# A change to a kernel

A Trainium2 kernel in raw Bass. Each change is traced through the code before it is run; then its result is given, and at the end why.

## The inputs

From the reference program:

~~~python
D_MODEL = 2048
BATCH = 1
SEQ = 256
DEPTH = 1
DEC_BATCH = 8
DEC_SEQ = 1
PAST_LEN = 2048
PAGE_SIZE = 128
MIX_WIDTH = D_MODEL
GLA_WIDTH = MIX_WIDTH // 2
RWKV_WIDTH = MIX_WIDTH - GLA_WIDTH
GLA_HEADS = 4
GLA_DV = GLA_WIDTH // GLA_HEADS
GLA_DK = GLA_DV // 2
GLA_KEY_WIDTH = GLA_HEADS * GLA_DK
GLA_GATE_RANK = 16
GLA_GATE_NORMALIZER = 16.0
GLA_CHUNK = 64
RWKV_HEAD = 64
RWKV_HEADS = RWKV_WIDTH // RWKV_HEAD
RWKV_W_RANK = 64
RWKV_A_RANK = 64
RWKV_G_RANK = 128
GLA_SPLITS = (GLA_KEY_WIDTH, GLA_KEY_WIDTH, GLA_WIDTH, GLA_GATE_RANK, GLA_WIDTH)
RWKV_SPLITS = (RWKV_WIDTH, RWKV_W_RANK, RWKV_WIDTH, RWKV_WIDTH, RWKV_A_RANK, RWKV_G_RANK)
GLA_COLS = sum(GLA_SPLITS)
RWKV_COLS = sum(RWKV_SPLITS)
IN_COLS = GLA_COLS + RWKV_COLS
N_GROUPS = 4
EXPERTS_PER_GROUP = 8
TOP_K_IN_GROUP = 2
EXPERT_FF = 512
NORM_EPS = 1e-6
GLA_NORM_EPS = 1e-5
RWKV_GN_EPS = 64e-5
kernel_name = 'hymba_gla_rwkv7_hmoe_adaln'
~~~

The reference program's inputs, by name, type and shape:

~~~text
x_prompt: float32 [1, 256, 2048]
x_sample: float32 [8, 1, 2048]
state_gla: float32 [1, 8, 4, 128, 256]
state_rwkv: float32 [1, 8, 16, 64, 64]
state_shift: float32 [1, 8, 3328]
c_prompt: float32 [1, 2048]
c_sample: float32 [8, 2048]
w_ada: float32 [1, 2048, 12288]
b_ada: float32 [1, 12288]
norm_mix: float32 [1, 2048]
norm_ffn: float32 [1, 2048]
w_in: float32 [1, 2048, 6416]
gla_gate_w2: float32 [1, 16, 512]
gla_gate_b: float32 [1, 512]
gla_norm: float32 [1, 256]
rwkv_mu: float32 [1, 3328]
rwkv_w0: float32 [1, 1024]
rwkv_w2: float32 [1, 64, 1024]
rwkv_a0: float32 [1, 1024]
rwkv_a2: float32 [1, 64, 1024]
rwkv_g2: float32 [1, 128, 1024]
rwkv_k_k: float32 [1, 1024]
rwkv_k_a: float32 [1, 1024]
rwkv_r_k: float32 [1, 16, 64]
rwkv_gn_w: float32 [1, 1024]
rwkv_gn_b: float32 [1, 1024]
w_out: float32 [1, 2048, 2048]
w_router_group: float32 [1, 2048, 4]
w_router_expert: float32 [1, 2048, 32]
w_exp_gate: float32 [1, 4, 8, 2048, 512]
w_exp_up: float32 [1, 4, 8, 2048, 512]
w_exp_down: float32 [1, 4, 8, 512, 2048]
norm_final: float32 [2048]
w_ada_final: float32 [2048, 4096]
b_ada_final: float32 [4096]
~~~

## The kernel

This version passes the check below. Parts that the changes do not touch are left out, as marked.

~~~python
from contextlib import ExitStack
import numpy as np
import concourse.bass as bass
from concourse import mybir
F32 = mybir.dt.float32
F32R = mybir.dt.float32r
I32 = mybir.dt.int32
ALU = mybir.AluOpType
ACT = mybir.ActivationFunctionType
AX = mybir.AxisListType
P = 128
D = 2048
KD = D // P
NP_ = 256
NS = 8
NT = NP_ + NS
TC = NP_ // P
COND = 1 + NS
CPAD = 32
BANK = 512
# ... lines 21 to 37 left out
EPS, GLA_EPS, GN_EPS = 1e-6, 1e-5, 64e-5
# ... lines 39 to 44 left out
M_SH1, M_SC1, M_GT1, M_SH2, M_SC2, M_GT2, M_SHF, M_SCF = range(8)
def hymba_layer(nc, x_prompt, x_sample, state_gla, state_rwkv, state_shift, c_prompt, c_sample,
# ... lines 47 to 50 left out
                y_prompt, y_sample, sg_prompt, sr_prompt, ss_prompt, sg_sample, sr_sample, ss_sample, scratch):
    ctx = ExitStack()
    with ctx:
        sems = {}
        def S(name):
            if name not in sems:
                sems[name] = ctx.enter_context(nc.semaphore(name))
            return sems[name]
# ... lines 59 to 73 stand in the diff
                if name in steps.split():
                    return S(sem), steps.split().index(name) + 1
            raise KeyError(name)
        def sb(name, cols, rows=P, dt=F32):
            return ctx.enter_context(nc.sbuf_tensor(name, [rows, cols], dt))
        sizes = (("ring", (MOE_SLOTS - 1) * RING + KD * NT), ("ht", KD * NT), ("g2", 1024), ("pj", NTILE * NT))
        with ExitStack() as parts:
            ring_r, ht_r, g2_r, pj_r = (parts.enter_context(nc.sbuf_tensor(f"{name}_parts", [P, cols], F32R))
                                  for name, cols in sizes)
        ring, ht_flat, g2, pj_flat = (sb(name, cols) for name, cols in sizes)
        ta = ring[:, MIX_SLOTS * RING:MOE_SLOTS * RING]
        tb = ring[:, 2 * RING:MIX_SLOTS * RING]
        xt_flat = sb("xt", KD * NT)
        xt = xt_flat[:].rearrange("p (k n) -> p k n", n=NT)
        ht = ht_flat[:].rearrange("p (k n) -> p k n", n=NT)
        pj = pj_flat[:].rearrange("p (k n) -> p k n", n=NT)
        mod = sb("mod", 8 * KD * COND)[:].rearrange("p (s k n) -> p s k n", s=8, n=COND)
        vecs = sb("vecs", V_END)
        ident = sb("ident", P)
        ones = sb("ones", P)
# ... lines 94 to 100 left out
        misc = sb("misc", 1040)
# ... lines 102 to 106 left out
        gscale = sb("gscale", KD * COND)[:].rearrange("p (k n) -> p k n", n=COND)
# ... lines 108 to 110 left out
        pb = [ctx.enter_context(nc.psum_tensor(f"pb{i}", [P, BANK], F32)) for i in range(8)]
# ... lines 112 to 180 left out
        SI = 8
# ... lines 182 to 197 left out
        h_tok = room(TC * D).rearrange("p (c k r) -> p c k r", c=TC, r=P)
        xg = room(KD * P).rearrange("p (k s) -> p k s", s=P)
# ... lines 200 to 205 left out
        y_hi, y_lo = (pj_r[:, at[0] + i * D:at[0] + (i + 1) * D] for i in range(2))
        hs_tok = xg.rearrange("p k s -> p (k s)")[0:NS].rearrange("p (k r) -> p k r", r=P)
# ... lines 208 to 211 left out
        assert at[0] + 2 * D <= NTILE * NT
        pwt = g2_r[:, 0:NT]
        h2s = misc[:, 0:KD * NS].rearrange("p (k n) -> p k n", n=NS)
        slot_no = misc[:, 128:256].rearrange("p (a s) -> p a s", a=2)
        own_slot = misc[0:NS, 256:384]
        own_w = comb[:, TC, :]
        eight = misc[:, 384:392]
        acc_s = misc[:, 392:520].rearrange("p (k n) -> p k n", n=NS)
# ... lines 220 to 229 stand in the diff
            return mem[:, s * RING:(s + 1) * RING].rearrange("p (k c) -> p k c", c=256)[:, :, m * P:(m + 1) * P]
        def ada_src(sec):
            return (w_ada[0, :, sec * D:(sec + 1) * D] if sec < 6 else
                    w_ada_final[:, (sec - 6) * D:(sec - 5) * D]).rearrange("(k p) c -> p k c", p=P)
        x_again = pj_flat[:, TK7 * NT:TK7 * NT + TC * D].rearrange("p (c d) -> p c d", d=D)
        x_kept = mod[:, M_SCF, :, 1:COND]
# ... lines 236 to 246 left out
        def early_slot(j):
            return pj_flat[:, EARLY_AT[j % 3]:EARLY_AT[j % 3] + D]
# ... lines 249 to 262 left out
        def levels(flat, size):
            v = flat.rearrange("p (b n) -> p b n", n=size)
            return v, v[:, :, size // 2 - 1:size // 2].to_broadcast([P, GLA_H * NP_ // size, size])
# ... lines 266 to 277 left out
        EARLY_PER_TILE = (0, 1, 2, 1, 2, 1, 2, 1, 2, 2, 2, 1, 2, 2, 1, 2, 2, 1, 2, 2, 1)
        GROUPS = [slice(c * CH, (c + 1) * CH) for c in range(NCH)] + [slice(NP_, NT)]
        def gn_step(n, i):
            last = NCH - 1
# ... lines 282 to 295 stand in the diff
        R2_SLOTS = (1, 2, 0)
        OUT_SLOTS = (0, 1, 2, 3)
        LEVELS = 8
        @block.sync
        def _(sp):
            def ada_load(sec):
                src = ada_src(sec)
                for i in range(8):
# ... lines 304 to 306 left out
                    sp.dma_start(slot(s).rearrange("p (k c) -> p k c", c=D), src[:, 2 * i:2 * i + 2, :])\
                        .then_inc(S(f"ring_full{s}"), 16)
            sp.dma_start(c_row[0:1, :], c_prompt).then_inc(S("c_in"), 16)
            sp.dma_start(c_row[1:COND, :], c_sample).then_inc(S("c_in"), 16)
# ... lines 311 to 368 left out
            def out_load(i):
# ... lines 370 to 372 left out
                elif s == 3:
                    sp.wait_ge(S("rs_out"), 16 * RD // SI)
                    sp.wait_ge(S("ys_row"), RD // SI)
                    sp.wait_ge(*once("sr_ps"))
# ... lines 377 to 383 left out
            sp.wait_ge(*once("sr_ps"))
            sp.wait_ge(S("ck_s"), 2 * NCH)
            def expert_load(pair, step, freed=None):
                for q in range(2):
# ... lines 388 to 400 left out
                    sp.dma_start(slot(s).rearrange("p (k f) -> p k f", f=src.shape[2]), src)\
# ... lines 402 to 409 left out
            sp.wait_ge(*once("cap_ready"))
# ... lines 411 to 416 left out
            for b in (0, 1, 2, 3, 4, 5, 6, 7):
                if b in END_DVE:
                    sp.wait_ge(S("yo_d"), END_DVE.index(b) + 1)
                else:
                    sp.wait_ge(S("yo_p"), END_ACT.index(b) + 1)
                cols = slice((b // 2) * BANK, (b // 2 + 1) * BANK)
# ... lines 423 to 429 stand in the diff
            link = Chain(pool, "consts")
            link(pool.memset(ident[:], 0.0))
            link(pool.memset(bones[:], 0.0))
            link(pool.memset(ones[:], 1.0))
# ... lines 434 to 437 left out
            link(pool.affine_select(out=ident[:], in_=ident[:], compare_op=ALU.not_equal, fill=1.0, base=0,
                                    pattern=[[-1, P]], channel_multiplier=1))
            link(pool.affine_select(out=mstrict[:], in_=ones[:], compare_op=ALU.is_gt, fill=0.0, base=0,
                                    pattern=[[1, P]], channel_multiplier=-1))
            for h in range(2):
                r = slice(RD * h, RD * h + RD)
# ... lines 444 to 451 left out
            pool.dma_start(gl_w, w_in[0, :, D:D + GATE_RANK].rearrange("(k p) c -> p k c", p=P)).then_inc(S("shift_in"), 16)
# ... lines 453 to 492 left out
            pool.tensor_copy(gla_to.rearrange("p (h d) -> p h d", d=P),
                             ident[0:GLA_H, 0:GLA_H].unsqueeze(2).to_broadcast([GLA_H, GLA_H, P])).then_inc(S("consts"), 1)
# ... lines 495 to 498 left out
            for first, last in ((0, 7), (7, 14), (14, 16)):
                at = (pj_flat[:, TWA * NT:TWA * NT + 252], pj_flat[:, TGL * NT:TGL * NT + 252], rstd[:, 0:72])[first // 7]
                at = at.rearrange("p (k c) -> p k c", c=NG + NEXP)
                rows = slice(first * P, last * P)
# ... lines 503 to 527 left out
            for n in range(RD // SI):
                rows = slice(n * SI, (n + 1) * SI)
# ... lines 530 to 542 left out
                pool.dma_start(state_out[:, rows, :], s_).then_inc(S("rs_out"), 16)
                rs_link(pool.tensor_tensor(rt, s_, over_i(vr), ALU.mult))
                sum_keys(rt)
                pool.tensor_copy(y_row[:, rows].unsqueeze(2), rt[:, :, 0:1]).then_inc(S("ys_row"), 1)
# ... lines 547 to 559 left out
            def out_weight_lo(t):
                pool.wait_ge(S("w_hi"), IN_TILES + t + 1)
                s, m = out_slot(t // 2), t % 2
                pool.tensor_tensor(weight_tile(ring_r, s, m), weight_tile(ring, s, m), w_hi[:, m].bitcast(F32),
# ... lines 564 to 573 left out
            rlink(pool.tensor_copy(own_slot.rearrange("p (a s) -> p a s", a=2)[:, :, 0:NS], ident[0:NS, 0:NS].unsqueeze(1).to_broadcast([NS, 2, NS])))
            for k in range(KD):
# ... lines 576 to 580 left out
                pool.tensor_tensor(u_mid[k % 2][:, NP_:NT], xt[:, k, NP_:NT], gscale[:, k, 1:COND], ALU.mult)\
                    .then_inc(S("um_pool"), 1)
                if k < KD - 1:
                    pool.wait_ge(S("sq_mid"), k + 1)
                    if k == 0:
                        pool.tensor_copy(sq_acc, sq_mid[0]).then_inc(S("sq_acc"), 1)
                    else:
# ... lines 588 to 597 stand in the diff
                pool.tensor_tensor(dst, dst, row, ALU.add).then_inc(S("yo_p"), 1)
        @block.scalar
        def _(act):
            act.wait_ge(S("c_in"), 32)
# ... lines 602 to 604 left out
            rows = [[b_ada[0], b_ada_final],
# ... lines 606 to 611 left out
            for g, group in enumerate(rows):
                at = 0
                for v in group:
# ... lines 615 to 619 left out
                    else:
                        n = v.shape[0] // P
# ... lines 622 to 629 left out
            def root(n):
                act.wait_ge(S("ms_sum"), n)
                act.activation(rstd, rstd, ACT.Sqrt).then_inc(S("rms_root"), 1)
            def ada(sec):
# ... lines 634 to 638 left out
                act.copy(early_row if sec in (2, 3) else ada_row[:], pb[7][:]).then_inc(S("ada_evac"), 1)
            for k in range(KD):
                act.wait_ge(S("xT_ps"), k + 1)
                act.copy(xt[:, k, :], pb[2 + k % 4][:, 0:NT]).then_inc(S("xT_evac"), 1)
# ... lines 643 to 648 left out
            def upper(q):
                for k in range(4 * q, 4 * q + 4):
                    act.activation(ht[:, k, 0:NP_], ht[:, k, 0:NP_], ACT.Identity, bias=mod[:, M_SH1, k, 0:1],
                                   scale=gscale[:, k, 0:1]).then_inc(S("h_act"), 1)
            def hi(q):
                act.copy(ht_hi[:, 4 * q:4 * q + 4, :], ht[:, 4 * q:4 * q + 4, :]).then_inc(S("h_hi"), 1)
            def weight_hi(t):
# ... lines 656 to 659 left out
                act.copy(w_hi[:, t % 2], weight_tile(ring, in_slot(t), t % 2)).then_inc(S("w_hi"), 1)
            def evac(t):
                act.wait_ge(S("in_ps"), t + 1)
                src, d = pb[t % 2][:, 0:NT], IN_DEST[t]
                if t >= GLA_TILES:
                    act.activation(pj[:, d, :], src, ACT.Identity, scale=om_mu[:, d - TR:d - TR + 1])
                    act.copy(so_raw[:, d - TR, :], src[:, NP_ - 1:NT]).then_inc(S("ev_a"), 1)
# ... lines 667 to 674 left out
            def level_exp(l):
                act.wait_ge(S("lv_d"), l + 1)
                link(act.activation(e_flat, e_flat, ACT.Abs))
                act.activation(e_flat, e_flat, ACT.Exp, scale=-1.0).then_inc(S("lv_e"), 1)
# ... lines 679 to 691 left out
            act.copy(gl_hi, gl_w).then_inc(once("gl_hi")[0], 1)
# ... lines 693 to 725 left out
            def v_out(i):
                act.wait_ge(S("vt_ps"), i + 1)
                act.copy(v_tok[:, i // 2, (i % 2) * BANK:(i % 2 + 1) * BANK], pb[6][:]).then_inc(S("vt_evac"), 1)
# ... lines 729 to 755 left out
            act.copy(k_row, pb[2][0:NS, :]).then_inc(once("ks_evac")[0], 1)
# ... lines 757 to 788 left out
            def rate_out(first, n):
                for i in range(first, first + n):
                    t = i % 8
                    act.wait_ge(S("rs_ps"), i + 1)
                    dst, at = ((t0, V_W0), (rb, V_A0))[i // 8]
# ... lines 794 to 824 left out
            act.activation(gla_row, gla_row, ACT.Sqrt).then_inc(once("gla_root")[0], 1)
# ... lines 826 to 828 left out
            act.activation(kn, pb[7][0:RH, 0:NT], ACT.Sqrt).then_inc(once("kn_root")[0], 1)
# ... lines 830 to 842 left out
            act.activation(sv[:, :, 1, :], t0[:, :, NP_:NT], ACT.Exp, scale=-HALF_E).then_inc(once("sv_w")[0], 1)
# ... lines 844 to 847 left out
            act.copy(ht[:, 0:8, :], o_gla).then_inc(once("gla_moved")[0], 1)
            act.wait_ge(S("ev_a"), GLA_TILES // 2 + 26)
            for b in range(7):
                act.wait_ge(S("so_ps"), b + 1)
                n = min(BANK, RCOLS - b * BANK)
                act.copy(shift_out[:, b * BANK:b * BANK + n], pb[b % 2][0:COND, 0:n]).then_inc(S("so_evac"), 1)
# ... lines 854 to 862 left out
            def out_hi(ks):
                act.copy(ht_hi[:, ks, :], ht[:, ks, :]).then_inc(S("o_hi"), 1)
# ... lines 865 to 868 left out
            def gn_sqrt(n):
                g = GROUPS[n]
                act.wait_ge(S("gn_dve"), gn_step(n, 1))
                act.activation(rb[:, :, g], rb[:, :, g], ACT.Sqrt).then_inc(S("gn_act"), 1)
# ... lines 873 to 876 left out
            for c in range(NCH):
                def inverse_out(l):
                    for hf in range(2):
                        js = slice(4 * hf, 4 * hf + 4)
                        act.wait_ge(S("iv_p"), c * 10 + (2 * l - 1 + hf))
                        act.copy(pm[:, js, :], eight(P_BANKS[hf])[:, 0:4, :]).then_inc(S("iv_pe"), 1)
                def turned_out(i, dst, bank):
                    act.wait_ge(S("ck_v"), c * 3 + (i + 1))
                    act.copy(dst, eight(bank)).then_inc(S("ck_ve"), 1)
# ... lines 886 to 893 left out
                if c == 0:
                    act.wait_ge(*once("sh_rows_ps"))
                    act.copy(sh_turned, pb[6][:]).then_inc(once("sh_rows_ev")[0], 1)
                act.wait_ge(S("ck_u"), c + 1)
                act.copy(um, eight(3)).then_inc(S("ck_ue"), 1)
# ... lines 899 to 905 left out
                for hf in range(2):
                    act.wait_ge(S("ck_sa"), c * 2 + (hf + 1))
                    act.copy(sa[:, 4 * hf:4 * hf + 4, :], eight(P_BANKS[hf])[:, 0:4, :]).then_inc(S("ck_sae"), 1)
                act.wait_ge(S("ck_y"), c * 2 + 2)
                act.copy(y8[:, :, c * CH:(c + 1) * CH], eight(3)).then_inc(S("ck_yev"), 1)
            act.wait_ge(*once("sr_ps"))
            act.copy(sr_new, eight(0)).then_inc(once("sr_evac")[0], 1)
            def out_weight_hi(t):
# ... lines 914 to 917 left out
                act.copy(w_hi[:, m], weight_tile(ring, s, m)).then_inc(S("w_hi"), 1)
            def x_out(k):
                act.wait_ge(S("xT_ps"), KD + k + 1)
                act.copy(xt[:, k, 0:NP_], pb[X_BANKS[k % 2]][:, 0:NP_]).then_inc(S("xT_evac"), 1)
# ... lines 922 to 934 left out
            def mid_parts(k):
# ... lines 936 to 939 left out
                act.activation(sq_mid[k % 2], xt[:, k, :], ACT.Square).then_inc(S("sq_mid"), 1)
# ... lines 941 to 960 left out
            act.activation(ms_all, ms_all, ACT.Sqrt).then_inc(once("ms_root")[0], 1)
            act.wait_ge(*once("lg_ps"))
            act.copy(lg_t, pb[6][0:NG + NEXP, 0:NT]).then_inc(once("lg_evac")[0], 1)
            mid_out(KD - 1)
            def tokens_out(c):
                act.wait_ge(*once("rs_mid"))
                act.wait_ge(S("h2t_evac"), KD)
                act.activation(h_tok[:, c], h_tok[:, c], ACT.Identity, scale=ms_tok[:, c:c + 1]).then_inc(S("h_norm"), 1)
            tokens_out(0)
            act.wait_ge(*once("rt_d1"))
            act.activation(g_exp, g_exp, ACT.Exp).then_inc(once("rt_e1")[0], 1)
            act.wait_ge(*once("rt_d2"))
            act.activation(e2, e2, ACT.Exp).then_inc(once("rt_e2")[0], 1)
            tokens_out(1)
            def sh_out(b):
                act.wait_ge(S("sh_ps"), b + 1)
# ... lines 977 to 983 stand in the diff
                act.wait_ge(S("m_ga"), ga + (b + 1))
                for j in range(4):
                    k = 4 * b + j
                    last = act.activation(own(xg[:, k:k + 1, :]),
                                          own(pb[GATHER_BANKS[b]][:, j * P:(j + 1) * P].rearrange("p (k s) -> p k s", s=P)),
                                          ACT.Identity, bias=shx[:, k, 0:1])
                last.then_inc(S("m_xga"), 1)
# ... lines 991 to 998 stand in the diff
                            .then_inc(S("m_yl"), 1)
                if isinstance(ps, int):
                    act.wait_ge(*once("cap_ready"))
                    counts["act"] = act.value_load(most[0:1, 0:1], min_val=0, max_val=NP_)
                with act.Fori(0, NPAIRS) as i:
# ... lines 1004 to 1008 left out
                    act.copy(pwt[:, 0:NP_], pb[7][:, 0:NP_]).then_inc(S("m_wte"), 1)
                    moe_gather_out(ps * GA + i * 4 + 4, 0)
                    act.wait_ge(S("m_hp"), t + 1)
                    act.copy(hid_t, pb[6][:].rearrange("p (c s) -> p c s", s=P)).then_inc(S("m_ht"), 1)
                    for n in range(4):
# ... lines 1014 to 1017 left out
                        act.copy(y_hi[:, n * BANK:(n + 1) * BANK], pb[2 + n][:]).then_inc(S("m_yh"), 1)
            moe_act(0)
            count = counts["act"]
            with act.If(count > CAP):
                with act.Fori(1, PASSES) as ps:
                    moe_act(ps)
            act.activation(root_in, root_in, ACT.Sqrt)
# ... lines 1025 to 1037 stand in the diff
                dst, _, c = y_end(b)
                rows = dst.shape[0]
                act.activation(dst, pb[END_BANKS[b % 6]][0:rows, :], ACT.Identity, scale=ms_tok[0:rows, c:c + 1])\
                    .then_inc(S("yo_a"), 1)
        @block.vector
        def _(dve):
# ... lines 1044 to 1047 left out
            dve.tensor_copy(ct[:, :, 0:COND], pb[0][:, 0:KD * COND].rearrange("p (k n) -> p k n", n=COND))\
# ... lines 1049 to 1065 left out
            def rms_start(n):
                dve.wait_ge(S("ms_ps"), n)
                dve.tensor_scalar(rstd, pb[0][:, 0:NT], 1.0 / D, EPS, ALU.mult, ALU.add).then_inc(S("ms_sum"), 1)
# ... lines 1069 to 1081 left out
            def ada(sec):
# ... lines 1083 to 1085 left out
                dst = mod[:, bass.ds(sec, 1)].rearrange("p o (g j) r -> p (o g) j r", g=4)
# ... lines 1087 to 1143 left out
            dve.tensor_copy(x_kept, xt[:, :, NP_:NT]).then_inc(once("x_kept")[0], 1)
# ... lines 1145 to 1299 left out
            dve.reciprocal(gla_row, gla_row).then_inc(once("gla_inv")[0], 1)
# ... lines 1301 to 1315 left out
            dve.reciprocal(kn, kn).then_inc(once("kn_inv")[0], 1)
# ... lines 1317 to 1398 left out
            for c in range(NCH):
# ... lines 1400 to 1421 left out
                if c == 1:
                    dve.tensor_copy(xt[:, :, NP_:NT], x_kept).then_inc(once("x_back")[0], 1)
# ... lines 1424 to 1428 left out
                for l in range(1, 6):
# ... lines 1430 to 1433 left out
                    if l == 5 and c == 0:
                        dve.wait_ge(*once("shx_ps"))
                        dve.tensor_copy(shx, pb[6][:, 0:KD * COND].rearrange("p (k n) -> p k n", n=COND))
                        dve.tensor_copy(shw_e, pb[6][0:NG + NEXP, 256:256 + COND]).then_inc(once("shx_ready")[0], 1)
# ... lines 1438 to 1463 left out
                for hf in range(2):
# ... lines 1465 to 1470 left out
                    dve.tensor_tensor(st[:, js, :], st[:, js, :],
                                      wc[:, js, c:c + 1].to_broadcast([P, 4, CH]), ALU.mult).then_inc(S("ck_s"), 1)
            dve.wait_ge(*once("ys_ps"))
# ... lines 1474 to 1505 left out
            for t in range(KD):
# ... lines 1507 to 1513 left out
                dve.tensor_tensor(xt[:, t, NP_:NT], xt[:, t, NP_:NT], tmp_s, ALU.add).then_inc(S("x1"), 1)
                if t + 2 < KD:
                    out_weight_lo(t + 2)
            for c, bank in enumerate(MS_BANKS):
                m = P if c != TC else NS
                dve.wait_ge(S("ms_ps"), 2 + c)
                dst = ms_tok[0:m, c:c + 1] if c <= TC else rs_own
# ... lines 1521 to 1523 left out
            dve.reciprocal(ms_all, ms_all).then_inc(once("rs_mid")[0], 1)
            dve.wait_ge(*once("rs_mid"))
            dve.wait_ge(*once("lgt_ps"))
# ... lines 1527 to 1540 left out
            dve.tensor_tensor(g_exp, lg[:, :, 0:NG], top_g.unsqueeze(2).to_broadcast([P, 3, NG]), ALU.subtract)\
                .then_inc(once("rt_d1")[0], 1)
# ... lines 1543 to 1549 left out
            dve.tensor_tensor(e2, top_2, top_1, ALU.subtract).then_inc(once("rt_d2")[0], 1)
            dve.wait_ge(*once("rt_e1"))
            link(dve.tensor_reduce(w_1, g_exp, axis=AX.X, op=ALU.add))
            dve.wait_ge(*once("rt_e2"))
# ... lines 1554 to 1562 left out
            dve.tensor_tensor(wide, oh_1.unsqueeze(2).to_broadcast([P, 3, NG, NE]), by_g, ALU.mult).then_inc(once("routed")[0], 1)
            dve.wait_ge(*once("routed"))
            dve.wait_ge(*once("hsx_ps"))
# ... lines 1566 to 1570 left out
            dve.wait_ge(*once("rk_ps"))
            sl = slots[:, :, 0:NEXP]
            link(dve.tensor_reduce(most_f, pb[1][:, 2 * NEXP:3 * NEXP], axis=AX.X, op=ALU.max))
            dve.tensor_copy(most[:, 0:1], most_f).then_inc(once("cap_ready")[0], 1)
# ... lines 1575 to 1584 left out
            def moe_gather_out(ga, b):
                dve.wait_ge(S("m_ga"), ga + (b + 1))
                dve.tensor_tensor(own(xg[:, 4 * b:4 * b + 4, :]), own(pb[GATHER_BANKS[b]][:].rearrange("p (k s) -> p k s", s=P)),
                                  shx[:, 4 * b:4 * b + 4, 0:1].unsqueeze(3).to_broadcast([P, 4, 2, CAP]), ALU.add)\
                    .then_inc(S("m_xgd"), 1)
            def moe_add(t):
                for k in range(KD):
# ... lines 1592 to 1594 left out
                    dve.scalar_tensor_tensor(out=xt[:, k, 0:NP_], in0=out[:, 0:NP_], scalar=mod[:, M_GT2, k, 0:1],
                                             in1=xt[:, k, 0:NP_], op0=ALU.mult, op1=ALU.add).then_inc(S("m_add"), 1)
            def moe_dve(ps):
                if not isinstance(ps, int):
                    dve.tensor_scalar(sl, sl, -float(CAP), None, ALU.add)
                    dve.memset(own_w, 0.0).then_inc(S("m_next"), 1)
                    dve.wait_ge(S("m_next"), ps)
# ... lines 1602 to 1607 stand in the diff
                if isinstance(ps, int):
                    counts["dve"] = dve.value_load(most[0:1, 0:1], min_val=0, max_val=NP_)
                with dve.Fori(0, NPAIRS) as i:
# ... lines 1611 to 1614 left out
                    for q in range(2):
                        r = slice(SLOT * q, SLOT * q + SLOT)
# ... lines 1617 to 1625 left out
                    for n in range(4):
                        dve.wait_ge(S("m_yh"), t * 4 + n + 1)
                        cols = slice(n * BANK, (n + 1) * BANK)
                        dve.tensor_tensor(y_lo[:, cols], pb[2 + n][:], y_hi[:, cols].bitcast(F32), ALU.subtract)\
# ... lines 1630 to 1634 left out
                    moe_dve(ps)
            for k in range(KD):
                dve.wait_ge(S("m_last"), k + 1)
                out = pb[LAST_BANKS[k % 3]]
# ... lines 1639 to 1663 stand in the diff
            pe.wait_ge(S("consts"), N_CONSTS)
            pe.wait_ge(*once("c_silu"))
            for k in range(KD):
                last = pe.transpose(pb[0][:, k * COND:(k + 1) * COND], c_row[:, k * P:(k + 1) * P], ident[0:COND, 0:COND])
            last.then_inc(once("cT_ps")[0], 1)
            def sum_squares(n):
                pe.wait_ge(S("norm_sq"), n + 3)
                for k in range(KD):
                    last = pe.matmul(pb[0][:, 0:NT], ones[:], ht[:, k, :], start=(k == 0), stop=(k == KD - 1))
                last.then_inc(S("ms_ps"), 1)
            def ada_piece(sec, i):
# ... lines 1675 to 1683 left out
                w = slot(s).rearrange("p (k c) -> p k c", c=D)
                for j in range(2):
                    k = 2 * i + j
                    for g in range(4):
                        last = pe.matmul(pb[7][g * CPAD:(g + 1) * CPAD, :], ct[:, k, :],
                                         w[:, j, g * BANK:(g + 1) * BANK], start=(k == 0), stop=(k == KD - 1))
# ... lines 1690 to 1708 left out
            def x_turn(q):
                for k in range(4 * q, 4 * q + 4):
# ... lines 1711 to 1715 left out
                    pe.transpose(bank[:, NP_:NT], x_row[:, k * P:(k + 1) * P], ident[0:NS, 0:NS]).then_inc(S("xT_ps"), 1)
# ... lines 1717 to 2049 left out
            def shift_logits():
# ... lines 2051 to 2053 left out
                pe.matmul(pb[6][0:NS, 36:72], shw_e[:, 1:COND], some, start=True, stop=True).then_inc(once("shw_ps")[0], 1)
# ... lines 2055 to 2200 left out
            last.then_inc(once("sr_ps")[0], 1)
            pe.wait_ge(S("ys_row"), RD // SI)
            pe.transpose(pb[5][0:RD, 0:P], y_row, ident[:]).then_inc(once("ys_ps")[0], 1)
# ... lines 2204 to 2237 left out
            def mid_turn(k):
# ... lines 2239 to 2242 left out
                pe.transpose(pb[7][0:NS, NP_:NP_ + P], u_mid[k % 2][:, NP_:NT], ident[:]).then_inc(S("h2t_ps"), 1)
# ... lines 2244 to 2273 left out
            mid_logits(KD - 1).then_inc(once("lg_ps")[0], 1)
            mid_turn(KD - 1)
            pe.wait_ge(*once("lg_evac"))
            for c in range(3):
                rows = P if c < TC else NS
                last = pe.transpose(pb[2][0:rows, c * 36:(c + 1) * 36], lg_t[:, c * P:c * P + rows], ident[0:36, 0:36])
            last.then_inc(once("lgt_ps")[0], 1)
# ... lines 2281 to 2293 stand in the diff
            for b in range(2):
                sh_turn(b)
            pe.wait_ge(S("h2t_evac"), KD)
            for k in range(KD):
                last = pe.transpose(pb[0][:, 128 + k * NS:128 + (k + 1) * NS], hs_tok[:, k, :], ident[0:NS, 0:NS])
            last.then_inc(once("hsx_ps")[0], 1)
            for b in range(2, 4):
                sh_turn(b)
            pe.wait_ge(*once("routed"))
            m = [wide[:, c].rearrange("p g e -> p (g e)") for c in range(TC)]
            pe.matmul(pb[1][:, 0:NEXP], mstrict[:], m[0], start=True, stop=True)
            pe.matmul(pb[1][:, NEXP:2 * NEXP], ones[:], m[0], start=True, stop=False)
            pe.matmul(pb[1][:, NEXP:2 * NEXP], mstrict[:], m[1], start=False, stop=True)
            pe.matmul(pb[1][:, 2 * NEXP:3 * NEXP], ones[:], m[0], start=True, stop=False)
            pe.matmul(pb[1][:, 2 * NEXP:3 * NEXP], ones[:], m[1], start=False, stop=True).then_inc(once("rk_ps")[0], 1)
            pe.wait_ge(*once("cap_ready"))
            def moe_gather(b):
                bank = pb[GATHER_BANKS[b]]
                for j in range(4):
                    for c in range(TC):
                        last = pe.matmul(bank[:, j * P:(j + 1) * P], h_tok[:, c, 4 * b + j, :], disp[:, c, :],
# ... lines 2315 to 2325 left out
            def moe_step(t, step):
# ... lines 2327 to 2329 left out
                if step < 4:
                    w = [slot(moe_slot(step, q)).rearrange("p (k f) -> p k f", f=FF) for q in range(2)]
                    for j in range(8):
                        k = step % 2 * 8 + j
                        for q in range(2):
                            last = pe.matmul(pb[step // 2][SLOT * q:SLOT * q + SLOT, :], xg[:, k, SLOT * q:SLOT * q + SLOT],
                                             w[q][:, j, :], start=(k == 0), stop=(k == KD - 1))
                else:
                    w = [slot(moe_slot(step, q)).rearrange("p (k f) -> p k f", f=D) for q in range(2)]
                    for n in range(4):
                        for j in range(2):
                            c = (step - 4) * 2 + j
                            for q in range(2):
                                last = pe.matmul(pb[2 + n][SLOT * q:SLOT * q + SLOT, :], hid_t[:, c, SLOT * q:SLOT * q + SLOT],
                                                 w[q][:, j, n * BANK:(n + 1) * BANK], start=(c == 0), stop=(c == 3))
# ... lines 2345 to 2347 left out
            def moe_pe(ps):
# ... lines 2349 to 2352 left out
                    pe.wait_ge(S("m_xgd"), ps * XG)
                else:
                    pe.wait_ge(S("h_norm"), TC)
# ... lines 2356 to 2363 stand in the diff
                    t, n, xg_out = ps * NPAIRS + i, ps * 17 + i, ps * XG + i * 2
                    pe.wait_ge(S("m_xga"), xg_out + 1)
                    pe.wait_ge(S("m_xgd"), xg_out + 1)
# ... lines 2367 to 2380 left out
                    for c in range(TC):
                        last = pe.transpose(pb[7][:, c * P:(c + 1) * P], disp[:, c, :], ident[:])
# ... lines 2383 to 2388 left out
                    for c in range(4):
                        last = pe.transpose(pb[6][:, c * P:(c + 1) * P], sg_in_rows[:, c, :], ident[:])
# ... lines 2391 to 2402 left out
            def last_scatter(k):
                pe.wait_ge(S("m_yl"), NPAIRS * 4 + k // 4 + 1)
                if k >= 3:
                    pe.wait_ge(S("m_done"), k - 2)
# ... lines 2407 to 2452 stand in the diff
N_MASKS = 8
N_STATE = 160
_OUTS = [("y_prompt", (1, NP_, D)), ("y_sample", (NS, 1, D)), ("sg_prompt", (1, 1, GLA_H, GLA_DK, GLA_DV)),
         ("sr_prompt", (1, 1, RH, RD, RD)), ("ss_prompt", (1, 1, RCOLS)), ("sg_sample", (1, NS, GLA_H, GLA_DK, GLA_DV)),
         ("sr_sample", (1, NS, RH, RD, RD)), ("ss_sample", (1, NS, RCOLS))]
def kernel(**inputs):
# ... lines 2459 to 2462 left out
    for name, value in inputs.items():
        a = np.ascontiguousarray(value)
        arrays[f"in_{name}"] = a
        args[name] = nc.dram_tensor(f"in_{name}", a.shape, mybir.dt.from_np(a.dtype), kind="ExternalInput").ap()
    for name, shape in _OUTS:
        args[name] = nc.dram_tensor(f"out_{name}", shape, F32, kind="ExternalOutput").ap()
# ... lines 2469 to 2472 left out
~~~

## The check

Each version is built for the chip and then run in the instruction-level simulator with its race detector on. The run must end, and the outputs must be finite and agree with the reference within bounds. A version can fail by a data race, a semaphore race, a deadlock, NaN or inf, wrong values, a read of memory that it has not written, or a refusal by the build. The simulator fills memory that was never written with NaN and refuses most reads of bytes that still belong to an earlier tile.

## Change 1, to the kernel above

~~~diff
--- before.py
+++ after.py
@@ -59,15 +59,15 @@
         ONCE = {
             "pe_step": (
                 "cT_ps vec_ps shs_ps gl_ps gz_ps vs_ps kd_ps ks_ps gst_ps os_ps gn_ps kn_ps sv_ps sh_rows_ps shx_ps shw_ps "
-                "sr_ps ys_ps lg_ps lgt_ps hsx_ps rk_ps rs_ps_end "),
+                "sr_ps ys_ps lg_ps lgt_ps hsx_ps rk_ps rs_ps_end rss_ps "),
             "act_step": (
                 "c_silu gl_hi g_ln eg kd_e vs_evac kd_evac ks_evac gst_evac gates_act "
                 "gos_evac gla_sq kk_sq gla_root kn_root rate sv_w gla_moved sv_rest sv_evac sh_rows_ev sr_evac ms_root "
-                "lg_evac rt_e1 rt_e2 sq_s rs_root "),
+                "lg_evac rt_e1 rt_e2 sq_s rs_root rss_root "),
             "dve_step": (
                 "c_zeroed cT_ready vecs_ready h_low gl_lo shs_ready x_kept gl_ready g_z g_log kd kk_raw gla_ms "
                 "gla_inv gla_done kn_inv cw ka kk_done ck_zero shx_ready shw_ready x_back y_all ms_ready rs_mid "
-                "rt_d1 rt_d2 routed cap_ready x2_s u_s rs_sum rs_tok "),
+                "rt_d1 rt_d2 routed cap_ready shs_in_ready x2_s u_s sqs_ready sqs_wide rs_sum rss_sum rs_tok rss_tok "),
         }
         def once(name):
             for sem, steps in ONCE.items():
@@ -220,10 +220,15 @@
         ms_tok = misc[:, 520:523]
         root_in = misc[:, 523:524]
         ms_all, rs_own = misc[:, 520:532], misc[:, 524:532]
-        sh_rows, shs_rows = ht_flat[:, 0:D], ht_flat[0:NS, D:2 * D]
+        sh_rows, shs_rows = ht_flat[:, 0:D], ht_flat[:, D:D + P]
+        shs_in = misc[:, 532:532 + P]
         sq_end = ring[:, 0:KD * NT].rearrange("p (k n) -> p k n", n=NT)
         u_end = ring[:, KD * NT:2 * KD * NT].rearrange("p (k n) -> p k n", n=NT)
-        y_tok, ys_tok = h_tok.rearrange("p c k r -> p c (k r)"), xg.rearrange("p k s -> p (k s)")[0:NS]
+        y_tok, ys_all = h_tok.rearrange("p c k r -> p c (k r)"), xg[:, 0, :]
+        sq_quad = ring[:, 2 * KD * NT:2 * KD * NT + 3 * NP_].rearrange("p (j n) -> p j n", n=NP_)
+        us_all = ring[:, 2 * KD * NT + 3 * NP_:2 * KD * NT + 3 * NP_ + P]
+        sqs_all = ring[:, 2 * KD * NT + 3 * NP_ + P:2 * KD * NT + 3 * NP_ + 2 * P]
+        sqs = ring[:, 2 * KD * NT + 3 * NP_ + 2 * P:2 * KD * NT + 3 * NP_ + 2 * P + NS]
         def slot(s):
             return ring[:, s * RING:(s + 1) * RING]
         def weight_tile(mem, s, m):
@@ -282,14 +287,13 @@
             return 3 * n + i + 1 if n < last else 3 * last + 2 * i + n - last + 1
         SUM_BANKS = (7, 5)
         END_BANKS = (4, 6, 3, 0, 1, 2)
-        END_DVE = (0, 2, 4, 6, 7, 9, 10, 11)
-        END_ACT = (1, 3, 5, 8)
+        END_DVE = (0, 2, 4, 6, 7, 8)
+        END_ACT = (1, 3, 5)
         def y_end(b):
             if b < 8:
                 cols = slice((b // 2) * BANK, (b // 2 + 1) * BANK)
                 return y_tok[:, b % 2, cols], sh_rows[:, cols], b % 2
-            cols = slice((b - 8) * BANK, (b - 7) * BANK)
-            return ys_tok[:, cols], shs_rows[:, cols], TC
+            return ys_all, shs_rows, TC
         def own(x):
             return x.rearrange("p k (q s) -> p k q s", q=2)[:, :, :, NS:SLOT]
         PIECES = 8
@@ -423,7 +427,7 @@
                 sp.dma_start(y_prompt[0, (b % 2) * P:(b % 2 + 1) * P, cols], y_tok[:, b % 2, cols]).then_inc(S("y_out"), 16)
             sp.wait_ge(S("yo_d"), len(END_DVE))
             sp.wait_ge(S("yo_p"), len(END_ACT))
-            sp.dma_start(y_sample[:, 0, :], ys_tok).then_inc(S("y_out"), 16)
+            sp.dma_start(y_sample[:, 0, :].rearrange("b (k d) -> (b k) d", d=P), ys_all).then_inc(S("y_out"), 16)
             sp.wait_ge(S("y_out"), 144)
         @block.gpsimd
         def _(pool):
@@ -588,10 +592,6 @@
                         pool.wait_ge(S("sq_acc"), k)
                         pool.tensor_tensor(sq_acc, sq_acc, sq_mid[k % 2], ALU.add).then_inc(S("sq_acc"), 1)
             pool.wait_ge(S("state_out"), 48)
-            for k in range(0, KD, 2):
-                pool.wait_ge(S("m_done"), k + 1)
-                pool.tensor_scalar(u_end[:, k, 0:NP_], xt[:, k, 0:NP_], gscale[:, k, 0:1], None, ALU.mult)\
-                    .then_inc(S("u_pool"), 1)
             for i, b in enumerate(END_ACT):
                 pool.wait_ge(S("yo_a"), i + 1)
                 dst, row, _ = y_end(b)
@@ -977,7 +977,7 @@
                 if b < 4:
                     act.copy(sh_rows[:, b * BANK:(b + 1) * BANK], pb[3 + b % 4][:]).then_inc(S("sh_evac"), 1)
                 else:
-                    act.copy(shs_rows[:, (b - 4) * BANK:(b - 3) * BANK], pb[3 + b % 4][0:NS, :]).then_inc(S("sh_evac"), 1)
+                    act.copy(shs_rows, pb[3 + b % 4][:, 0:P]).then_inc(S("sh_evac"), 1)
             for b in range(4):
                 sh_out(b)
             def moe_gather_out(ga, b):
@@ -991,8 +991,7 @@
             def moe_act(ps):
                 moe_gather_out(ps * GA, 0)
                 if isinstance(ps, int):
-                    for b in range(4, 8):
-                        sh_out(b)
+                    sh_out(4)
                     act.activation(y_hi, xt[:, 0:8, 0:NP_], ACT.Copy, scale=0.0)
                     for n in range(4):
                         act.activation(y_lo[:, n * BANK:(n + 1) * BANK], xt[:, 0:2, 0:NP_], ACT.Copy, scale=0.0)\
@@ -1025,13 +1024,14 @@
             for k in range(KD):
                 act.wait_ge(S("m_done"), k + 1)
                 act.activation(sq_end[:, k, 0:NP_], xt[:, k, 0:NP_], ACT.Square).then_inc(S("sq_end"), 1)
-                if k % 2:
-                    act.activation(u_end[:, k, 0:NP_], xt[:, k, 0:NP_], ACT.Identity, scale=gscale[:, k, 0:1])\
-                        .then_inc(S("u_act"), 1)
+                act.activation(u_end[:, k, 0:NP_], xt[:, k, 0:NP_], ACT.Identity, scale=gscale[:, k, 0:1])\
+                    .then_inc(S("u_act"), 1)
             act.wait_ge(*once("x2_s"))
             act.activation(sq_end[:, :, NP_:NT], xt[:, :, NP_:NT], ACT.Square).then_inc(once("sq_s")[0], 1)
             act.wait_ge(*once("rs_sum"))
-            act.activation(ms_tok, ms_tok, ACT.Sqrt).then_inc(once("rs_root")[0], 1)
+            act.activation(ms_tok[:, 0:TC], ms_tok[:, 0:TC], ACT.Sqrt).then_inc(once("rs_root")[0], 1)
+            act.wait_ge(*once("rss_sum"))
+            act.activation(ms_tok[:, TC:3], ms_tok[:, TC:3], ACT.Sqrt).then_inc(once("rss_root")[0], 1)
             act.wait_ge(*once("rs_tok"))
             for b in END_ACT:
                 act.wait_ge(S("yo_ps"), b + 1)
@@ -1602,6 +1602,8 @@
                     dve.wait_ge(S("m_ga"), ps * GA)
                 moe_dispatch(ps * 17, 0)
                 if isinstance(ps, int):
+                    dve.tensor_copy(shs_in.rearrange("p (b k) -> p k b", k=KD), mod[:, M_SHF, :, 1:COND])\
+                        .then_inc(once("shs_in_ready")[0], 1)
                     dve.scalar_tensor_tensor(out=gscale[:, :, :], in0=mod[:, M_SCF], scalar=1.0, in1=vec(V_NFIN, KD, COND),
                                              op0=ALU.add, op1=ALU.mult)
                 moe_gather_out(ps * GA, 1)
@@ -1639,25 +1641,44 @@
                 dve.tensor_tensor(acc_s[:, k, :], acc_s[:, k, :], out[:, NP_:NT], ALU.add)
                 dve.scalar_tensor_tensor(out=xt[:, k, 0:NP_], in0=out[:, 0:NP_], scalar=mod[:, M_GT2, k, 0:1],
                                          in1=xt[:, k, 0:NP_], op0=ALU.mult, op1=ALU.add).then_inc(S("m_done"), 1)
+                j, i = (k - 2) // 4, (k - 2) % 4
+                if k >= 3 and j < 3 and i > 0:
+                    dve.wait_ge(S("sq_end"), k - 1)
+                    if i > 1:
+                        dve.wait_ge(S("sq_quad"), 3 * j + i - 1)
+                    dve.tensor_tensor(sq_quad[:, j], sq_end[:, k - 3, 0:NP_] if i == 1 else sq_quad[:, j],
+                                      sq_end[:, k - 2, 0:NP_], ALU.add).then_inc(S("sq_quad"), 1)
             dve.wait_ge(S("m_done"), KD)
             link(dve.tensor_tensor(acc_s, acc_s, mod[:, M_GT2, :, 1:COND], ALU.mult))
             dve.tensor_tensor(xt[:, :, NP_:NT], xt[:, :, NP_:NT], acc_s, ALU.add).then_inc(once("x2_s")[0], 1)
             dve.wait_ge(*once("x2_s"))
-            dve.tensor_tensor(u_end[:, :, NP_:NT], xt[:, :, NP_:NT], gscale[:, :, 1:COND], ALU.mult).then_inc(once("u_s")[0], 1)
+            dve.tensor_tensor(us_all.rearrange("p (b k) -> p k b", k=KD), xt[:, :, NP_:NT], gscale[:, :, 1:COND], ALU.mult)\
+                .then_inc(once("u_s")[0], 1)
+            dve.wait_ge(*once("sq_s"))
+            dve.tensor_reduce(sqs, sq_end[:, :, NP_:NT].rearrange("p k b -> p b k"), axis=AX.X, op=ALU.add)\
+                .then_inc(once("sqs_ready")[0], 1)
+            dve.wait_ge(*once("sqs_ready"))
+            dve.tensor_copy(sqs_all.rearrange("p (b k) -> p b k", k=KD), sqs.unsqueeze(2).to_broadcast([P, NS, KD]))\
+                .then_inc(once("sqs_wide")[0], 1)
             dve.wait_ge(*once("rs_ps_end"))
             for c in range(TC):
-                dve.tensor_scalar(ms_tok[:, c:c + 1], pb[SUM_BANKS[c]][:, c:c + 1], 1.0 / D, EPS, ALU.mult, ALU.add)
-            dve.tensor_scalar(ms_tok[0:NS, TC:3], pb[7][0:NS, TC:3], 1.0 / D, EPS, ALU.mult, ALU.add)\
-                .then_inc(once("rs_sum")[0], 1)
+                last = dve.tensor_scalar(ms_tok[:, c:c + 1], pb[SUM_BANKS[c]][:, c:c + 1], 1.0 / D, EPS, ALU.mult, ALU.add)
+            last.then_inc(once("rs_sum")[0], 1)
+            dve.wait_ge(*once("rss_ps"))
+            dve.tensor_scalar(ms_tok[:, TC:3], pb[7][:, TC:3], 1.0 / D, EPS, ALU.mult, ALU.add).then_inc(once("rss_sum")[0], 1)
             dve.wait_ge(*once("rs_root"))
-            dve.reciprocal(ms_tok, ms_tok).then_inc(once("rs_tok")[0], 1)
+            dve.reciprocal(ms_tok[:, 0:TC], ms_tok[:, 0:TC]).then_inc(once("rs_tok")[0], 1)
+            dve.wait_ge(*once("rss_root"))
+            dve.reciprocal(ms_tok[:, TC:3], ms_tok[:, TC:3]).then_inc(once("rss_tok")[0], 1)
             dve.wait_ge(*once("rs_tok"))
-            dve.wait_ge(S("sh_evac"), 8)
+            dve.wait_ge(S("sh_evac"), 5)
             for b in END_DVE:
+                if b == 8:
+                    dve.wait_ge(*once("rss_tok"))
                 dve.wait_ge(S("yo_ps"), b + 1)
                 dst, row, c = y_end(b)
-                rows = dst.shape[0]
-                dve.scalar_tensor_tensor(out=dst, in0=pb[END_BANKS[b % 6]][0:rows, :], scalar=ms_tok[0:rows, c:c + 1],
+                w = dst.shape[1]
+                dve.scalar_tensor_tensor(out=dst, in0=pb[END_BANKS[b % 6]][:, 0:w], scalar=ms_tok[:, c:c + 1],
                                          in1=row, op0=ALU.mult, op1=ALU.add).then_inc(S("yo_d"), 1)
         @block.tensor
         def _(pe):
@@ -2281,13 +2302,11 @@
             def sh_turn(b):
                 if b >= 4:
                     pe.wait_ge(S("sh_evac"), b - 3)
-                for j in range(4):
-                    k = 4 * (b % 4) + j
-                    if b < 4:
-                        last = pe.matmul(pb[3 + b % 4][:, j * P:(j + 1) * P], mod[:, M_SHF, k, 0:1].to_broadcast([P, P]),
-                                         ident[:], start=True, stop=True)
-                    else:
-                        last = pe.transpose(pb[3 + b % 4][0:NS, j * P:(j + 1) * P], mod[:, M_SHF, k, 1:COND], ident[:])
+                    last = pe.transpose(pb[3 + b % 4][:, 0:P], shs_in, ident[:])
+                else:
+                    for j in range(4):
+                        last = pe.matmul(pb[3 + b % 4][:, j * P:(j + 1) * P],
+                                         mod[:, M_SHF, 4 * b + j, 0:1].to_broadcast([P, P]), ident[:], start=True, stop=True)
                 last.then_inc(S("sh_ps"), 1)
             pe.wait_ge(S("x1"), KD)
             pe.wait_ge(*once("ms_ready"))
@@ -2356,8 +2375,8 @@
                 moe_gather(0)
                 moe_gather(1)
                 if isinstance(ps, int):
-                    for b in range(4, 8):
-                        sh_turn(b)
+                    pe.wait_ge(*once("shs_in_ready"))
+                    sh_turn(4)
                 if isinstance(ps, int):
                     counts["pe"] = pe.value_load(most[0:1, 0:1], min_val=0, max_val=NP_)
                 with pe.Fori(0, NPAIRS) as i:
@@ -2407,46 +2426,52 @@
                 out = pb[LAST_BANKS[k % 3]][:, 0:NT]
                 pe.matmul(out, y_lo[:, k * P:(k + 1) * P], pwt, start=True, stop=False)
                 pe.matmul(out, y_hi[:, k * P:(k + 1) * P], pwt, start=False, stop=True).then_inc(S("m_last"), 1)
+            def last_sums(x, start, stop):
+                for c in range(TC):
+                    last = pe.matmul(pb[SUM_BANKS[c]][:, c:c + 1], x[:, c * P:(c + 1) * P], ones[:, 0:1], start=start, stop=stop)
+                return last
+            def last_quad(j):
+                pe.wait_ge(S("sq_quad"), 3 * j + 3)
+                last_sums(sq_quad[:, j], j == 0, False)
             def last_squares(k):
                 pe.wait_ge(S("sq_end"), k + 1)
-                for c in range(TC):
-                    last = pe.matmul(pb[SUM_BANKS[c]][:, c:c + 1], sq_end[:, k, c * P:(c + 1) * P], ones[:, 0:1],
-                                     start=(k == 0), stop=(k == KD - 1))
-                return last
+                return last_sums(sq_end[:, k, 0:NP_], False, k == KD - 1)
             def last_turn(b):
                 q, c = (b // 2, b % 2) if b < 8 else (b - 8, TC)
                 if c == TC:
                     pe.wait_ge(*once("u_s"))
                 else:
-                    pe.wait_ge(S("u_pool"), 2 * q + 2)
-                    pe.wait_ge(S("u_act"), 2 * q + 2)
+                    pe.wait_ge(S("u_act"), 4 * q + 4)
                 if b >= 6:
                     before = b - 6
                     if before in END_DVE:
                         pe.wait_ge(S("yo_d"), END_DVE.index(before) + 1)
                     else:
                         pe.wait_ge(S("yo_a"), END_ACT.index(before) + 1)
-                m = P if b < 8 else NS
-                for j in range(4):
-                    last = pe.transpose(pb[END_BANKS[b % 6]][0:m, j * P:(j + 1) * P], u_end[:, 4 * q + j, c * P:c * P + m], ident[:])
+                if c == TC:
+                    last = pe.transpose(pb[END_BANKS[b % 6]][:, 0:P], us_all, ident[:])
+                else:
+                    for j in range(4):
+                        last = pe.transpose(pb[END_BANKS[b % 6]][:, j * P:(j + 1) * P], u_end[:, 4 * q + j, c * P:(c + 1) * P], ident[:])
                 last.then_inc(S("yo_ps"), 1)
-            LAG = 3
-            for k in range(KD + LAG):
-                if k < KD:
-                    last_scatter(k)
-                if k >= LAG:
-                    last_squares(k - LAG)
+            for k in range(KD):
+                last_scatter(k)
                 if k in (8, 9):
                     last_turn(k - 8)
                 if k == 12:
                     pe.wait_ge(S("m_yl"), NPAIRS * 4 + 2)
                     last_turn(2)
-            pe.wait_ge(*once("sq_s"))
-            for k in range(KD):
-                last = pe.matmul(pb[7][0:NS, TC:3], sq_end[:, k, NP_:NT], ones[:, 0:1], start=(k == 0), stop=(k == KD - 1))
+                if k in (7, 11):
+                    last_quad(k // 4 - 1)
+            last_quad(2)
+            for k in range(12, KD):
+                last = last_squares(k)
             last.then_inc(once("rs_ps_end")[0], 1)
             pe.wait_ge(S("m_done"), KD)
-            for b in range(3, 12):
+            last_turn(3)
+            pe.wait_ge(*once("sqs_wide"))
+            pe.matmul(pb[7][:, TC:3], sqs_all, ones[:, 0:1], start=True, stop=True).then_inc(once("rss_ps")[0], 1)
+            for b in range(4, 9):
                 last_turn(b)
 N_VEC = 2 + 11 + 7 + 1
 N_CONSTS = 12
~~~

### Trace

1. The diff, in order:
 - The step lists gain `rss_ps`, `rss_root`, `shs_in_ready`, `sqs_ready`, `sqs_wide`, `rss_sum` and `rss_tok`.
 - `shs_rows` becomes `ht_flat[:, D:D + P]`, and `shs_in` takes misc 532:660. `ys_all` is `xg[:, 0, :]`. `sq_quad`, `us_all`, `sqs_all` and `sqs` take ring columns past `2*KD*NT`.
 - `END_DVE` and `END_ACT` shrink to nine pieces, and the `y_sample` DMA is reshaped.
 - The Pool `u_end` loop goes, and ScalarE writes every `u_end`.
 - `sh_out(4)` and `sh_turn(4)` each replace four pieces.
 - The square root and reciprocal are split into prompt and sample columns.
 - VectorE builds `sq_quad`, packs `us_all`, and reduces and widens the sample squares.
 - TensorE uses quad sums and a separate sample sum into `pb[7][:, TC:3]`.

2. Step numbering: does each list follow its engine's issue order? VectorE: cap_ready, shs_in_ready, x2_s, u_s, sqs_ready, sqs_wide, rs_sum, rss_sum, rs_tok, rss_tok. The printed code issues them so. TensorE has rs_ps_end then rss_ps; ScalarE has sq_s, rs_root, rss_root. The numbers match.

3. Sizes. Ring additions start at 8448: `sq_quad` 8448:9216, `us_all` 9216:9344, `sqs_all` 9344:9472, `sqs` 9472:9480. A slot view of two rows of D gives RING 4096, so this lies in slot 2, which the end of `u_end` already enters. misc 532:660 is inside 1040; other owners of those columns would be in omitted lines. `ys_all`, `us_all` and `shs_in` are all [128,128]. No printed size is exceeded.

4. Shift rows: who fills `shs_in` before TensorE reads it? VectorE copies `mod[:, M_SHF, :, 1:COND]` into column order (b,k), all 128 columns, and increments. TensorE does `pe.wait_ge(*once("shs_in_ready"))`, then `sh_turn(4)` waits for `sh_evac >= 1`, which frees bank 3, and transposes. ScalarE's `sh_out(4)` waits `sh_ps >= 5`. VectorE's final wait is `sh_evac >= 5`, and ScalarE makes exactly five copies. Gathers 0 and 1 precede the new TensorE wait, so ScalarE and VectorE get their inputs. That path closes.

5. Quads in `sq_quad`, by hand. k=2 gives i=0, so nothing. k=3: j=0, i=1, waits `sq_end >= 2`, adds squares 0 and 1. k=4 waits `sq_end >= 3` and `sq_quad >= 1`, adds square 2. k=5 waits 4 and 2, adds square 3. k=7, 8, 9 take squares 4 to 7; k=11, 12, 13 take 8 to 11, the last waiting `sq_end >= 12`. k=15 gives j=3 and is skipped. Total increments are 9, and `last_quad(2)` waits for 9. Squares 12 to 15 go through `last_squares`, stop at 15. The sum covers all sixteen.

6. Can quads deadlock? `last_quad(0)` at TensorE k=7 needs VectorE k=5, which needs `m_last >= 6` (issued) and `sq_end >= 4`, from `m_done >= 4`. `last_quad(1)` at k=11 needs VectorE k=9, whose scatter is also issued. `last_quad(2)` needs k=13, after all scatters. None circles back.

7. `u_end`: `last_turn(0)` and `(1)` wait `u_act >= 4`, `last_turn(2)` waits 8, `last_turn(7)` waits 16. ScalarE increments once per k, sixteen times. The removed Pool block carried only `m_done` waits; ScalarE has its own. No consumer still names `u_pool` in the printed lines.

8. Sample output: partition b*16+k of `ys_all` holds features k*128 onward of sample b, and the DMA target is `"b (k d) -> (b k) d"`. `sqs` is [128,8], broadcast to (b,k), so the ones matmul gives each of 128 rows its sample's sum. `y_out` ends at 9*16 = 144. Piece 8 uses bank 3 (8 % 6 = 2), and `last_turn(8)` waits for `yo_d` of piece 2. Values and counts agree.

9. The sums' banks. `SUM_BANKS = (7, 5)`: the prompt sum for c=0 sits in `pb[7][:, 0:1]`. The old code wrote `pb[7][0:NS, TC:3]` before the single `rs_ps_end` increment, so VectorE read bank 7 only after all those writes. Now `rs_ps_end` fires first, and TensorE continues with `last_turn(3)`, `pe.wait_ge(*once("sqs_wide"))`, and `pe.matmul(pb[7][:, TC:3], sqs_all, ...)`.

10. What orders that matmul against VectorE's prompt read? VectorE issues the `sqs_wide` copy, waits for `rs_ps_end`, then reads `pb[SUM_BANKS[c]][:, c:c + 1]`, with c=0 on bank 7. The matmul's latest VectorE prerequisite is `sqs_wide`, which comes before that read. `last_turn(3)` adds only `u_act >= 8` (b=3 is below 6) and writes bank 0. VectorE waits for `rss_ps` only after both prompt reads. Neither access waits for the other.

11. Do they meet in time? `rs_ps_end` needs only `sq_end >= 16`, `sq_quad >= 9` and TensorE's own work. `sqs_wide` additionally needs x2_s, the sample square after ScalarE's last Identity, a reduce and a copy. Thus `rs_ps_end` may already be met, and `sqs_wide` then releases both the matmul into bank 7 and VectorE's next instruction, which reads bank 7. Columns 2 and 0 differ, but both accesses cover all four quadrants. The Trainium skill's PSUM page states that a TensorE write and a VectorE read on one bank and quadrant collide whatever columns they touch, and that nothing in hardware arbitrates.

12. Is data also lost through `start=True`? That page says it clears only written bits, so the column 0 value survives; the fault is the bank conflict itself. The later sample read is covered: VectorE waits `rss_ps` before reading column 2. The split roots use disjoint columns of `ms_tok` and have their own waits.

13. Forecast: quads, counts, packing and wait cycles close. One fault stands: the `rss_ps` matmul into bank 7 and the VectorE read of `pb[7][:, 0:1]` are unordered, and both can be released by `sqs_wide`. The race check should report a PSUM bank conflict. The remaining doubt is whether it judges by bank rather than by bytes, and omitted owners of misc columns.

Verdict before the run: it fails with a data race (chance of passing: 14 in 100).

### Result

The version failed with a data race.

~~~text
PsumBankConflict: PSUM bank conflict (core 0): PE WRITE(pb7) and the earlier DVE READ(pb7) both use PSUM bank 7, partitions 0-31, and nothing orders them: the earlier instruction is DVE instruction #1436 and engine PE is only synchronized with DVE instructions through #1435.
Prior Instruction I-3855 : DVE TensorScalarPtr wait:S[pe_step]>=23 out=[dt.float32@misc_set+520:[[1040, 128], [1, 1]]] in=[dt.float32@pb7_set:[[512, 128], [1, 1]], 0.00048828125, 0.000001] op0=AluOpType.mult reverse0=False op1=AluOpType.add reverse1=False apply_transpose=False is_tensor_scalar_addr=False is_scalar_tensor_tensor=False is_tensor_tensor_scan=False negate_second_output=False 
Current Instruction I-11533 :  PE Matmult wait:S[dve_step]>=35 out=[dt.float32@pb7_set+2:[[512, 128], [1, 1]]] in=[dt.float32@ones_set:[[128, 128], [1, 1]], dt.float32@ring_set+9344:[[24704, 128], [1, 128]]] start_tensor_calc=True stop_tensor_calc=True tile_size=(128, 128) tile_position=(0, 0)  update:S[pe_step]++1
~~~

## Trying a fix

Steps 9 to 11 found it: DVE #1436 reads `pb7` column 0, while PE's matmul into `pb7_set+2` waits only for `dve_step` 35, `sqs_wide`, reaching DVE #1435. TensorE must wait for `rs_sum`, step 36, which follows both prompt reads and includes the widened squares.

~~~diff
--- before.py
+++ after.py
@@ -2470,5 +2470,5 @@
             pe.wait_ge(S("m_done"), KD)
             last_turn(3)
-            pe.wait_ge(*once("sqs_wide"))
+            pe.wait_ge(*once("rs_sum"))
             pe.matmul(pb[7][:, TC:3], sqs_all, ones[:, 0:1], start=True, stop=True).then_inc(once("rss_ps")[0], 1)
             for b in range(4, 9):
~~~

The wait for 36 covers the read of bank 7 and everything the old wait for 35 covered. No circle arises: `rs_sum` needs `rs_ps_end`, which TensorE signals earlier, and VectorE waits for `rss_ps` only after raising `rs_sum`. No count or space changes. The doubt left is in what the conflict hid: the last turns, the sample output, and left-out owners of shared columns. Chance of passing: 89 in 100.

The patched version passed the check.

The run confirms that waiting for `rs_sum` removes the conflict and that nothing behind it fails this check; the patched version was not run on a chip. The patch cures the fault. `rs_sum` rides on the c=1 read, so the sample matmul also waits for the bank 5 read, which the fault did not require. "TensorE must wait for `rs_sum`" is too strong: a sample sum in a free bank would also part the two accesses.

## Why change 1 failed

The rule that decides the case is in the Trainium skill's page on PSUM: two engines may not use one bank and quadrant at once, whatever the columns. The kernel before the change put the sample matmuls before the single `rs_ps_end` increment, so VectorE read only after all of those bank 7 writes. By that page a chip would be harmed when the accesses overlap: `PSUM_COLLISION` and mostly wrong data for the reader.

The trace in hindsight. The forecast was right, and steps 9 to 11 decided it. The result settles the doubt whether the check judges by bank: columns 2 and 0 were reported. The doubt about other owners of misc columns 532:660 rested on left-out lines; the patched version's pass raises no fault there. The quad counts (9 increments), five shift copies and 144 on `y_out` recount correctly, and the patched version keeps them unchanged.

To carry over. When one completion step over a PSUM bank is split so that a later matmul writes the same bank, check that the write and the other engine's read are ordered one way or the other, or lie in different banks or quadrants. The matmul may wait for a step raised by the read, or by a later compute instruction that the reader's engine issues before any wait for the matmul, or the read may wait for the matmul. A wait for the reader's preceding step, or use of other columns, is not enough.
